# A change to a kernel

A Trainium2 kernel in Tile. Each change is traced through the code before it is run; then its result is given, and at the end why.

## The inputs

From the reference program:

~~~python
D_MODEL = 2048
BATCH = 1
SEQ = 512
DEPTH = 1
DEC_BATCH = 8
DEC_SEQ = 4
PAST_LEN = 2048
PAGE_SIZE = 128
A_HEADS = 8
A_KV_HEADS = 4
A_HEAD_DIM = 128
A_WIDTH = A_HEADS * A_HEAD_DIM
A_KV_WIDTH = A_KV_HEADS * A_HEAD_DIM
IDX_HEADS = 16
IDX_DIM = 64
TOPK_MAX = 256
Q_BLOCK = 128
ROPE_THETA = 10000.0
CHUNK = 128
B_GROUPS = 8
B_GROUP_DIM = 128
B_WIDTH = B_GROUPS * B_GROUP_DIM
N_MEM = 256
M_HEADS = 4
M_HEAD_DIM = 256
M_WIDTH = M_HEADS * M_HEAD_DIM
EPS = 1e-6
SPLIT_SIZES = (A_WIDTH, A_KV_WIDTH, A_KV_WIDTH, IDX_HEADS * IDX_DIM, IDX_DIM, IDX_HEADS, A_WIDTH,
               B_WIDTH, B_WIDTH, B_WIDTH,
               M_WIDTH, M_WIDTH,
               D_MODEL, D_MODEL, D_MODEL)
D_IN = sum(SPLIT_SIZES)
kernel_name = "hybrid_dsa_chunkmlp_memxattn_step"
_gather_rows = jax.vmap(lambda rows, idx: rows[idx])
_first_inputs = setup_inputs
_narrow_inputs = setup_inputs
~~~

The reference program's inputs, by name, type and shape:

~~~text
x_prompt: float32 [1, 512, 2048]
x_sample: float32 [8, 4, 2048]
cache_k: float32 [160, 128, 4, 128]
cache_v: float32 [160, 128, 4, 128]
cache_kidx: float32 [160, 128, 64]
cache_mem_k: float32 [8, 256, 4, 256]
cache_mem_v: float32 [8, 256, 4, 256]
page_table: int32 [8, 16]
mem_prompt: float32 [1, 256, 2048]
g_pre: float32 [2048]
w_in: float32 [2048, 15440]
g_q: float32 [128]
g_k: float32 [128]
g_mq: float32 [256]
g_mk: float32 [256]
g_mem: float32 [2048]
w_mem_kv: float32 [2048, 2048]
g_sgu: float32 [1024]
w_s: float32 [8, 128, 128]
b_s: float32 [8, 128]
w_pa: float32 [1024, 2048]
w_pb: float32 [1024, 2048]
w_pc: float32 [1024, 2048]
w_out: float32 [2048, 2048]
~~~

## The kernel

This version passes the check below. Parts that the changes do not touch are left out, as marked.

~~~python
from collections import deque
from contextlib import ExitStack
import concourse.bass as bass
import concourse.tile as tile
from concourse import mybir
from concourse._compat import with_exitstack
F32 = mybir.dt.float32
F32R = mybir.dt.float32r
BF16 = mybir.dt.bfloat16
I32 = mybir.dt.int32
U32 = mybir.dt.uint32
AF = mybir.ActivationFunctionType
OP = mybir.AluOpType
AX = mybir.AxisListType
PSUM = bass.MemoryType.PSUM
DRAM = bass.MemoryType.DRAM
D = 2048
KT = 16
TP = 512
NS = 32
T = TP + NS
TH = T // 2
EPS = 1e-6
MASKED = -2.0e38
TAKEN = -3.0e38
SA = 128.0 ** -0.5
SC = 256.0 ** -0.5
PW = 512
NRAW = 6
NW = 4
NZ = 3
NG = 5
SLACK = 0.1
R1, R2 = 16, 0
PM = 0.5
A1, A2, A3 = 2.0, 2.0, 3.0
C_AQ, C_AK, C_AV, C_AQI, C_AKI = 0, 1024, 1536, 2048, 3072
C_AG, C_BU, C_BV, C_BG, C_CQ, C_CG, C_RA, C_RB, C_RC = (
    3152, 4176, 5200, 6224, 7248, 8272, 9296, 11344, 13392)
class Engine:
    def __init__(self, flow, engine, key):
        self.flow, self.engine, self.key = flow, engine, key
    def __getattr__(self, op):
        f = getattr(self.engine, op)
        def call(*args, **kwargs):
            r = f(*args, **kwargs)
            self.flow.enter(self.key, op, args, kwargs)
            return r
        return call
class Flow:
    def __init__(self):
        self.t = dict.fromkeys(("pe", "act", "dve", "pool", "sp", "hwdge", "dma"), 0.0)
        self.ready, self.used, self.by, self.tags = {}, {}, {}, {}
        self.table, self.last = None, {}
    def tile(self, pool, shape, dt, name, tag=None, bufs=None):
        ap = pool.tile(shape, dt, name=name, tag=tag or name, bufs=bufs)
        tn = ap.tensor
        seen = self.tags.setdefault(tn.tag, [])
        n = bufs or tn.bufs or tn.tag_meta.bufs
        if len(seen) >= n:
            self.ready[tn.name] = self.used.get(seen[-n], 0.0)
        seen.append(tn.name)
        return ap
    def sooner(self, a, b, margin):
        now = self.t["pe"]
        return max(self.t[a], now) + margin <= max(self.t[b], now)
    def due(self, *aps):
        return max(self.ready.get(a.tensor.name, 0.0) for a in aps) + SLACK
    def part(self, ap, time):
        self.ready[ap.tensor.name] = time
    def enter(self, key, op, args, kwargs):
        aps = []
        for x in list(args) + list(kwargs.values()):
            if isinstance(x, bass.AP):
                aps.append(x)
            elif isinstance(x, bass.IndirectOffsetOnAxis):
                aps.append(x.ap)
        out = kwargs.get("out", args[0] if args else None)
        outs = [a for a in (out, kwargs.get("accum_out")) if isinstance(a, bass.AP)]
        ins = [a for a in aps if not any(a is o for o in outs)]
        start = self.t[key]
# ... lines 82 to 97 left out
        for a in ins:
            m = 1
            for d in a.shape[1:]:
                m *= d
            if key != "pe":
                n = max(n, m)
        if key == "pe":
            if op == "transpose":
                c = 0.109
# ... lines 107 to 110 left out
            else:
                c = max(n / 600, 0.03)
        elif "dma" in op:
            size = 4 * n * out.shape[0]
            if key == "pool":
                self.t[key] = start + 1.1
                start += 1.7
            else:
                self.t[key] = start + 0.05
                self.t["hwdge"] = max(start, self.t["hwdge"]) + 0.475
                start = self.t["hwdge"] + 0.65
            self.t["dma"] = max(start, self.t["dma"]) + size / 360e3
            end = self.t["dma"] + 1.0
            for a in aps:
                self.used[a.tensor.name] = max(self.used.get(a.tensor.name, 0.0), end)
            for a in outs:
                self.ready[a.tensor.name] = end
                self.by[a.tensor.name] = "dma"
            return
        elif key == "act":
            c = n / 1200 + (0.19 if "accum_out" in kwargs else 0.09)
            func = args[2] if op == "activation" else None
            if func in (AF.Exp, AF.Sigmoid) and func != self.table:
# ... lines 134 to 153 left out
    def log(self, *what):
        pass
    def _stall(self, side, main):
        pass
    def _awake(self, s):
        w = s[1]
        return w is None or (w() if callable(w) else w <= self.t["pe"] + 0.05)
    def _step(self, s):
        try:
            s[1] = next(s[0])
            return True
        except StopIteration:
            return False
    def run(self, main, side):
        side = [[g, None] for g in side]
        main = [main, None]
        while main or side:
# ... lines 171 to 183 left out
            if not moved:
                self._stall(side, main)
                times = [s[1] for s in side + ([main] if main else []) if not callable(s[1])]
                self.t["pe"] = max(self.t["pe"] + 0.05, min(times)) if times else self.t["pe"] + 0.5
                self.idle = getattr(self, "idle", 0) + (0 if times else 1)
                assert self.idle < 20000, "no stream can go on"
def halves(ap):
    return ap.rearrange("p (a b) -> p a b", a=2)
@with_exitstack
def decoder_step(
    ctx: ExitStack, tc: tile.TileContext,
    x_prompt, x_sample, cache_k, cache_v, cache_kidx, cache_mem_k, cache_mem_v, page_table,
    mem_prompt, g_pre, w_in, g_q, g_k, g_mq, g_mk, g_mem, w_mem_kv, g_sgu, w_s, b_s,
    w_pa, w_pb, w_pc, w_out, rope_tab,
    y_prompt, y_sample, k_prompt, v_prompt, kidx_prompt, mem_k_prompt, mem_v_prompt,
    k_sample, v_sample, kidx_sample, chunk_v_sample,
):
    nc = tc.nc
    flow = Flow()
    V, S, G, PE, SP = (Engine(flow, e, k) for e, k in (
        (nc.vector, "dve"), (nc.scalar, "act"), (nc.gpsimd, "pool"), (nc.tensor, "pe"), (nc.sync, "sp")))
    due = flow.due
    xp = x_prompt.rearrange("b s d -> (b s) d")
    xs = x_sample.rearrange("b t d -> (b t) d")
    mem = mem_prompt.rearrange("b s d -> (b s) d")
    yp = y_prompt.rearrange("b s d -> (b s) d")
    ys = y_sample.rearrange("b t d -> (b t) d")
    consts = ctx.enter_context(tc.tile_pool(name="consts", bufs=1))
    wp = ctx.enter_context(tc.tile_pool(name="wp", bufs=NW))
    big = ctx.enter_context(tc.tile_pool(name="big", bufs=2))
    small = ctx.enter_context(tc.tile_pool(name="small", bufs=4))
    zp = ctx.enter_context(tc.tile_pool(name="zp", bufs=2, space=PSUM))
    sp = ctx.enter_context(tc.tile_pool(name="sp", bufs=1, space=PSUM))
    dram = ctx.enter_context(tc.tile_pool(name="dram", bufs=1, space=DRAM))
    ctx.enter_context(tc.manual_schedule())
    def scratch(name, shape):
        return dram.tile(shape, F32, name=name)
# ... lines 221 to 242 left out
    def sm(shape, name, dt=F32, bufs=None):
        return flow.tile(small, shape, dt, name, bufs=bufs)
    def psum_tile(tag):
        return flow.tile(sp, [128, 512], F32, tag, bufs=2 if tag == "pa" else 1)
    def psum(tag):
        t = psum_tile(tag)
        yield due(t)
        return t
    def bcast(dst, src_ap, n, parts=128):
        SP.dma_start(dst, bass.AP(tensor=src_ap.tensor, offset=src_ap.offset, ap=[[0, parts], [1, n]]))
    ident = consts.tile([128, 128], F32, name="ident")
    warm = consts.tile([128, 1], F32, name="warm")
    G.memset(warm, 0.0)
    S.activation(warm, warm, AF.Identity, scale=1.0)
# ... lines 257 to 259 left out
    junks = deque(consts.tile([128, 256], BF16, name="junk_v%d" % i) for i in range(4))
    def junk(p, n):
        junks.rotate()
        return junks[0][:p, :n]
    junk_a = consts.tile([128, 128], BF16, name="junk_a")
    gT = consts.tile([128, 18], F32, name="gT")
    GMQ = 16
    def rsqrt(ss, n, p, w, name="rsq"):
        v, i, y, t = (sm([128, 8], name + x, dt, bufs=2)[:p, :w]
                      for x, dt in (("v", F32), ("i", I32), ("y", F32), ("t", F32)))
        V.tensor_scalar(v, ss, 1.0 / n, EPS, op0=OP.mult, op1=OP.add)
        V.tensor_scalar(i, v.bitcast(I32), 1, None, op0=OP.logical_shift_right)
        V.tensor_scalar(i, i, -1.0, 1597463007.0, op0=OP.mult, op1=OP.add)
        cur = i.bitcast(F32)
        for _ in range(3):
            V.tensor_mul(t, cur, cur)
            V.scalar_tensor_tensor(t, t, -0.5, v, op0=OP.mult, op1=OP.mult)
            V.scalar_tensor_tensor(y, t, 1.5, cur, op0=OP.add, op1=OP.mult)
            cur = y
        return y
    def split_from(hi, lo, src):
        S.copy(hi, src)
        V.tensor_sub(lo, src, hi)
    def mm3(out, a, b, start=True, stop=True):
        PE.matmul(out, a[0], b[0], start=start, stop=False)
        PE.matmul(out, a[0], b[1], start=False, stop=False)
        PE.matmul(out, a[1], b[0], start=False, stop=stop)
    def tr(out, in_):
        p = in_.shape[0]
        PE.transpose(out, in_, ident[:p, :p])
    class Unit:
        def __init__(self, parts, emit, done, cond=None, after=None):
            self.parts, self.emit, self.done, self.cond, self.after = parts, emit, done, cond, after
    class Weights:
        def __init__(self):
            self.parts, self.raw, self.hl, self.loaded, self.used = [], {}, {}, 0, 0
        def add(self, units):
            for u in units:
                u.first = len(self.parts)
                self.parts += u.parts
        def load(self):
            if self.loaded < len(self.parts):
                src, k, n = self.parts[self.loaded]
                raw = flow.tile(wp, [128, PW], F32, "raw", bufs=NRAW)
                SP.dma_start(raw[:, :k * n].rearrange("p (k n) -> p k n", k=k), src)
                self.raw[self.loaded] = raw[:, :k * n], k
                self.loaded += 1
        def stream(self):
            i = 0
            while i < len(self.parts):
# ... lines 310 to 314 left out
                n = raw.shape[-1]
                pool = ep if i < len(mem_units) * 16 and i % 2 else wp
                hi, lo = (flow.tile(pool, [128, PW], F32R, x, bufs=4)[:, :n] for x in ("whi", "wlo"))
                S.copy(hi, raw)
# ... lines 319 to 322 left out
    def project(units):
        for u in units:
            if u.cond:
                yield u.cond
            z = flow.tile(zp, [128, 2, 512], F32, "z")
            for h in range(len(u.parts)):
                i = u.first + h
                yield lambda: i in weights.hl
                hl = weights.hl.pop(i)
                yield due(*hl)
                yield from u.emit(z, h, hl)
                weights.used += 1
            if u.after:
                yield u.after
            r = u.done(z)
            if r is not None:
                yield from r
            yield None
    def columns(w, c0, m, kts, rhs, done, cond=None, ready=None, over=None):
        n = PW // 128
        parts = [(w[h * n * 128:(h + 1) * n * 128, c0:c0 + m].rearrange("(k p) c -> p k c", p=128), n, m)
                 for h in range(kts // n)]
        def emit(z, h, hl):
            for kk in range(n):
                kt = h * n + kk
                if ready and not ready(kt)():
                    yield ready(kt)
                xh, xl = rhs(kt)
                if ready:
                    yield due(xl)
                for wt, xt in ((0, 0), (0, 1), (1, 0)):
                    for a in range(2):
                        PE.matmul(z[:m, a, :TH], hl[wt][:, kk, :], (xh, xl)[xt][:, a * TH:(a + 1) * TH],
                                  start=(kt == 0 and wt + xt == 0), stop=(kt == kts - 1 and wt == 1))
                if over:
                    over()
                if kk % 2 == 1:
                    yield
        return Unit(parts, emit, lambda z: done(z[:, :, :TH]), cond)
    early = ExitStack()
    ep = early.enter_context(tc.tile_pool(name="early", bufs=1))
    grows = ep.tile([18, 128], F32, name="grows")
    memT = [ep.tile([128, KT, 256], F32R, name="memT%d" % i) for i in range(2)]
    hT = [flow.tile(big, [128, KT, T], F32R, "x35") for i in range(2)]
    gmk_b = ep.tile([128, 256], F32, name="gmk_b")
    gB = ep.tile([128, D], F32, name="gB")
    flags = {}
    def have(*names):
        return lambda: all(n in flags for n in names)
    def xin():
        return flow.tile(ep, [128, D], F32, "xin", bufs=2)
    def sumsq_rows(src, n, p):
        jk = flow.tile(ep, [128, D], BF16, "junk", bufs=1)
        ss = sm([128, 1], "ss")
        S.activation(jk[:p], src, AF.Square, accum_out=ss[:p])
        return ss[:p]
    def early_stream():
        rows = []
        rows = [xin(), xin()]
        arrive = {}
        for q in range(4):
            cs = slice(q * 512, (q + 1) * 512)
            for t in range(2):
                SP.dma_start(rows[t][:, cs], mem[t * 128:(t + 1) * 128, cs])
                arrive[t, q] = due(rows[t]) - SLACK
            if q == 0:
                SP.dma_start(grows[0:16], g_mem.rearrange("(k p) -> k p", p=128))
                SP.dma_start(grows[16:18], g_mq.rearrange("(k p) -> k p", p=128))
            weights.load()
            if q % 2 == 0:
                weights.load()
        bcast(gB, g_pre, D)
        bcast(gmk_b, g_mk, 256)
        tags = ("pa", "pa", "pp", "ps")
        n = 0
        for q in range(4):
            for t in range(2):
                flow.part(rows[t], arrive[t, q])
                yield due(rows[t])
                tp = yield from psum(tags[n % 3])
                n += 1
                for kk in range(4):
                    kt = q * 4 + kk
                    tr(tp[:, kk * 128:(kk + 1) * 128], rows[t][:, kt * 128:(kt + 1) * 128])
                if n == 1:
                    gps = psum_tile("ps")
                    yield due(grows)
                    tr(gps[:, :18], grows)
                    V.tensor_copy(gT, gps[:, :18])
                yield due(tp)
                for m in range(2):
                    for kk in range(4):
                        kt = q * 4 + kk
                        src = tp[:, kk * 128:(kk + 1) * 128]
                        gcol = gT[:, kt:kt + 1]
                        hi, lo = (x[:, kt, t * 128:(t + 1) * 128] for x in memT)
                        if m == 0:
                            S.activation(hi, src, AF.Identity, scale=gcol)
                        else:
                            V.scalar_tensor_tensor(lo, src, gcol, hi, op0=OP.mult, op1=OP.subtract)
            flags["mem%d" % q] = 1
        for t in range(2):
            ss = sumsq_rows(rows[t], D, 128)
            flags["memrs%d" % t] = rsqrt(ss, D, 128, 1, "mrs%d" % t)
        flags["mem"] = 1
        xrows = {}
        def fetch(t):
            if t < 5:
                p = 128 if t < 4 else NS
                xt = xin()
                SP.dma_start(xt[:p], xp[t * 128:(t + 1) * 128] if t < 4 else xs)
                xrows[t] = xt, p
        def scale(t):
            xt, p = xrows[t]
            yield due(xt)
            r = rsqrt(sumsq_rows(xt[:p], D, p), D, p, 1)
            for q in range(2):
                cs = slice(q * 1024, (q + 1) * 1024)
                V.scalar_tensor_tensor(xt[:p, cs], xt[:p, cs], r, gB[:p, cs], op0=OP.mult, op1=OP.mult)
                yield None
        fetch(0)
        fetch(1)
        yield from scale(0)
        for t in range(5):
            xt, p = xrows.pop(t)
            if t < 4:
                yield from scale(t + 1)
            for q in range(4):
                yield due(xt)
                tp = yield from psum(tags[n % 4])
                n += 1
                for kk in range(4):
                    kt = q * 4 + kk
                    tr(tp[:, kk * 128:kk * 128 + p], xt[:p, kt * 128:(kt + 1) * 128])
                yield due(tp)
                src = tp.rearrange("p (k t) -> p k t", k=4)[:, :, :p]
                split_from(hT[0][:, q * 4:q * 4 + 4, t * 128:t * 128 + p],
                           hT[1][:, q * 4:q * 4 + 4, t * 128:t * 128 + p], src)
            fetch(t + 2)
        flags["h"] = 1
    def h_rhs(kt):
        return hT[0][:, kt, :], hT[1][:, kt, :]
    mem_jobs = deque()
    def mem_stream():
        for _ in range(4):
            yield lambda: mem_jobs
            c, mos = mem_jobs.popleft()
            for t in range(2):
                mo = mos[t]
                if c < 2:
                    ss = sm([128, 2], "ss2")
                    for hh in range(2):
                        part = mo[:, hh * 256:(hh + 1) * 256]
                        V.scalar_tensor_tensor(junk(128, 256), part, 1.0, part, op0=OP.mult, op1=OP.mult,
                                               accum_out=ss[:, hh:hh + 1])
                    r = rsqrt(ss, 256, 128, 2)
                    for hh in range(2):
                        part = mo[:, hh * 256:(hh + 1) * 256]
                        V.scalar_tensor_tensor(part, part, r[:, hh:hh + 1], gmk_b, op0=OP.mult, op1=OP.mult)
                yield due(mo)
                rows = slice(t * 128, (t + 1) * 128)
                dst = (mem_k_prompt if c < 2 else mem_v_prompt).rearrange("b s h d -> (b s) (h d)")
                cc = slice((c % 2) * 512, (c % 2) * 512 + 512)
                SP.dma_start(dst[rows, cc], mo)
                SP.dma_start((mk_d if c < 2 else mv_d)[rows, cc], mo)
    def mem_unit(c):
        n = PW // 512
        parts = [(w_mem_kv[h * n * 128:(h + 1) * n * 128, c * 512:(c + 1) * 512].rearrange("(k p) c -> p k c", p=128),
                  n, 512) for h in range(KT // n)]
        def emit(z, h, hl):
            for kk in range(n):
                kt = h * n + kk
                while "mem%d" % (kt // 4) not in flags:
                    yield have("mem%d" % (kt // 4))
                for t in range(2):
                    a = [m[:, kt, t * 128:(t + 1) * 128] for m in memT]
                    mm3(z[:, t, :], a, (hl[0][:, kk, :], hl[1][:, kk, :]), start=kt == 0, stop=kt == KT - 1)
                yield
        def done(z):
            mos = []
            for t in range(2):
                mo = flow.tile(ep, [128, 512], F32, "mo", bufs=4)
                S.activation(mo, z[:, t, :], AF.Identity, scale=flags["memrs%d" % t])
                mos.append(mo)
            mem_jobs.append((c, mos))
        return Unit(parts, emit, done, after=have("mem"))
# ... lines 509 to 511 left out
    def zfree():
        return live[0] < NZ
    def keep_z(job, m=128):
        def done(z):
            zc = flow.tile(mpool["z"], [128, T], F32, "zc", bufs=NZ)
            S.copy(halves(zc[:m]), z[:m])
            live[0] += 1
            jobs.append(job(zc))
        return done
    def r_done(n, f):
        def done(z):
            sg = flow.tile(mpool["r"], [128, T], F32, "rz", bufs=1)
            S.activation(halves(sg), z, AF.Sigmoid)
            SP.dma_start(r_d[n][f * 128:(f + 1) * 128, :], sg)
        return done
    def in_unit(c0, job, m=128):
        return columns(w_in, c0, m, KT, h_rhs, keep_z(job, m), zfree)
# ... lines 529 to 532 left out
    JOB = {}
    def late(name, *a):
        return lambda zc: JOB[name](zc, *a)
    def with_r(unit, n=1):
        in_units.append(unit)
        for _ in range(n):
            if r_units:
                in_units.append(r_units.popleft())
    first = in_unit(C_AQI, late("qi", 0))
    first.cond = lambda: zfree() and "h" in flags
    in_units.append(first)
    for m in range(1, 8):
# ... lines 545 to 573 left out
    def o_rhs(n):
        return lambda k: o_parts[n, k]
    def o_ready(n):
        return lambda k: lambda: (n, k) in o_parts
    def o_over():
        freed[0] += 1
    freed = [0]
    def merge_done(n, f):
        def done(z):
            mstate["evac"](n, f, z)
        return done
# ... lines 585 to 589 left out
    out_units = [columns(w_out, f * 128, 128, KT, lambda k: (mT[0][:, k, :], mT[1][:, k, :]),
                         (lambda f: lambda z: mstate["out"](f, z))(f)) for f in range(KT)]
    weights.add(mem_units + in_units + tail_units + merge_units + out_units)
    wstream = weights.stream()
    class Until:
        def __init__(self, gen):
            self.gen, self.wait, self.over = gen, None, False
# ... lines 597 to 611 left out
    def phase_main(units, name):
        yield from project(units)
        ended[name] = 1
# ... lines 615 to 617 left out
    def pool(name):
        return side.enter_context(tc.tile_pool(name=name, bufs=1))
# ... lines 620 to 622 left out
    def TP_(name="tp", dt=F32):
        return flow.tile(tpool, [128, T], dt, name, tag="tp", bufs=4)
    def KK(name="kk", dt=F32R, n=512):
        return flow.tile(kpool, [128, T], dt, name, tag="kk", bufs=8)[:, :n]
    def PT(name="pt", dt=F32):
        return flow.tile(apool, [128, 512], dt, name, tag="pt", bufs=4)
    def PH(name="ph", dt=F32R):
        return flow.tile(apool, [128, 512], dt, name, tag="ph", bufs=4)
    def OT(name="ot"):
        return flow.tile(apool, [128, 256], F32, name, tag="ot", bufs=2)
    def TS(name="ts", dt=F32):
        return flow.tile(spool, [128, 512], dt, name, tag="ts", bufs=5)
    def RP(name="rp"):
        return flow.tile(rpool, [128, 2 * T], F32, name, tag="rp", bufs=2)
    def K1(shape, name, dt=F32):
        return flow.tile(keep, shape, dt, name)
    def v4(ap, a=4):
        return ap[:, :512].rearrange("p (a b) -> p a b", a=a)
# ... lines 641 to 651 left out
    sc = flow.tile(keep, [64, 1028], F32, "sc", bufs=1)
# ... lines 653 to 656 left out
    tab = {}
    def rope_rows(src, blk, cos, sin, p):
        sw = TP_("sw")
        for b in range(p // blk):
            o, i = b * blk, (b ^ 1) * blk
            S.copy(sw[o:o + blk], src[i:i + blk])
        V.tensor_mul(src[:p], src[:p], cos[:p])
        G.tensor_mul(sw[:p], sw[:p], sin[:p])
        yield due(sw)
        V.tensor_add(src[:p], src[:p], sw[:p])
    def sample_tr(src, n=128):
        tp = yield from psum("pp")
        tr(tp[:NS, :n], src[:n, TP:])
        yield due(tp)
        o = sm([NS, 128], "orow2", bufs=3)
        S.copy(o[:, :n], tp[:NS, :n])
        yield due(o)
        return o[:, :n]
    def prompt_tr(src, n=128):
        tp = yield from psum("pp")
        for t in range(4):
            tr(tp[:, t * n:(t + 1) * n], src[:n, t * 128:(t + 1) * 128])
        yield due(tp)
        return tp[:, :4 * n].rearrange("p (t c) -> p t c", t=4)
    def job_qi(zc, m):
        yield due(zc)
        yield from rope_rows(zc, 32, tab["cosi"], tab["sini"], 128)
        yield due(zc)
        SP.dma_start(qi_d[m * 128:(m + 1) * 128, :], zc)
        live[0] -= 1
        if m == 7:
            flags["qi"] = 1
    def job_ki(zc):
        yield due(zc)
# ... lines 691 to 703 left out
        SP.dma_start(w_d, wT[:NS, 4, :])
        flags["ki"] = 1
        tp = yield from prompt_tr(zc, 64)
        o = TP_("orow")
# ... lines 708 to 714 left out
    def rope_table(g):
        t = RP("rtab")[:, :1024].rearrange("p (k t c) -> p k t c", k=4, t=4)
        cs = TP_("cs")[:, :512].rearrange("p (i t c) -> p i t c", i=2, t=4)
        for i in range(2):
            SP.dma_start(cs[:, i], rope_tab[2 + i, :TP, :64].rearrange("(t p) c -> p t c", p=128))
        gb = sm([128, 128], "gb128", bufs=1)
        bcast(gb, g, 128)
        yield due(cs, gb)
        for k, (i, o) in enumerate(((0, 0), (1, 64), (0, 64), (1, 0))):
            V.tensor_mul(t[:, k], cs[:, i], gb[:, None, o:o + 64].to_broadcast([128, 4, 64]))
        return t
    def norm_rope(zc, tb):
        tp = yield from prompt_tr(zc)
        y = v4(TP_("y"))
        S.copy(y, tp)
        ss = sm([128, 4], "ss4", bufs=2)
        for t in range(4):
            S.activation(junk_a, y[:, t, :], AF.Square, accum_out=ss[:, t:t + 1])
        yield due(ss)
        r = rsqrt(ss, 128, 128, 4)
        for t in range(4):
            V.tensor_scalar(y[:, t, :], y[:, t, :], r[:, t:t + 1], None, op0=OP.mult)
# ... lines 737 to 746 left out
    def rows4(d):
        return d.rearrange("(t p) c -> p t c", p=128)
    def job_k(zc, g):
        if g == 0:
            tab["q"] = yield from rope_table(g_q)
            tab["k"] = yield from rope_table(g_k)
        yield due(zc)
        o2 = yield from sample_tr(zc)
        SP.dma_start(raw_d[:, 1024 + g * 128:1024 + (g + 1) * 128], o2)
        o = yield from norm_rope(zc, tab["k"])
        live[0] -= 1
        SP.dma_start(kcols[:, :, g * 128:(g + 1) * 128], o)
        SP.dma_start(rows4(k_d)[:, :, g * 128:(g + 1) * 128], o)
    def job_v(zc, g):
        yield due(zc)
        o2 = yield from sample_tr(zc)
        SP.dma_start(v_sample.rearrange("b s h d -> (b s) (h d)")[:, g * 128:(g + 1) * 128], o2)
        SP.dma_start(vs_d[:, g * 128:(g + 1) * 128], o2)
        tp = yield from prompt_tr(zc)
        live[0] -= 1
        o = v4(TP_("vrow"))
        S.copy(o, tp)
        yield due(o)
        SP.dma_start(vcols[:, :, g * 128:(g + 1) * 128], o)
        SP.dma_start(rows4(v_d)[:, :, g * 128:(g + 1) * 128], o)
    def job_q(zc, h):
        yield due(zc)
        o2 = yield from sample_tr(zc)
        SP.dma_start(raw_d[:, h * 128:(h + 1) * 128], o2)
        o = yield from norm_rope(zc, tab["q"])
        live[0] -= 1
        SP.dma_start(rows4(q_d)[:, :, h * 128:(h + 1) * 128], o)
        if h % 2:
            flags["kvq%d" % (h // 2)] = 1
    def job_cq(zc, h, dt):
        yield due(zc)
# ... lines 783 to 785 left out
        for t in range(4):
            S.activation(junk_a, tp[:, t, :], AF.Square, accum_out=ssc[dt][:, t:t + 1])
        SP.dma_start(cq_d[(2 * h + dt) * 128:(2 * h + dt + 1) * 128, :], zc[:, :TP])
        live[0] -= 1
        if dt:
            ss = sm([128, 4], "ssc", bufs=1)
            V.tensor_add(ss, ssc[0], ssc[1])
            r = rsqrt(ss, 256, 128, 4)
            V.tensor_scalar(cms[:, h, :], r, SC, None, op0=OP.mult)
            flags["cq%d" % h] = 1
    ssc = [K1([128, 4], "ssc%d" % i) for i in range(2)]
    def job_bv(zc, g):
        yield due(zc)
        gc = slice(g * 128, (g + 1) * 128)
        o2 = yield from sample_tr(zc)
        SP.dma_start(bv_d[TP:, gc], o2)
        S.activation(junk_a[:NS], o2, AF.Square, accum_out=ssq[:NS, 4, g:g + 1])
        tp = yield from prompt_tr(zc)
        live[0] -= 1
        o = v4(TP_("bvrow"))
        S.copy(o, tp)
        for t in range(4):
            S.activation(junk_a, o[:, t, :], AF.Square, accum_out=ssq[:, t, g:g + 1])
        yield due(o)
        SP.dma_start(bvd[:, :, gc], o)
        if g == 7:
            flags["bv"] = 1
    mix = {}
    def job_bu(zc, g):
        yield have("mix%d" % g)
        mix[g] = s = TP_("mix")
        SP.dma_start(s, mix_d[g * 128:(g + 1) * 128, :])
        yield due(zc, s)
        V.tensor_mul(s, zc, s)
        live[0] -= 1
    def silu_times(zc, o, dst):
        sg = TP_("sg")
        S.activation(sg, zc, AF.Sigmoid)
        V.tensor_mul(o, o, zc)
        yield due(sg)
        V.tensor_mul(o, o, sg)
        live[0] -= 1
        yield due(o)
        SP.dma_start(dst, o)
    def job_bg(zc, g):
        yield due(zc)
        yield from silu_times(zc, mix.pop(g), gb_d[g * 128:(g + 1) * 128, :])
    def job_gate(zc, f, o_d, g_d, *ready):
        yield have(*ready)
        o = TP_("ol")
        rows = slice(f * 128, (f + 1) * 128)
        SP.dma_start(o, o_d[rows, :])
        yield due(zc, o)
        yield from silu_times(zc, o, g_d[rows, :])
    JOB.update(qi=job_qi, ki=job_ki, k=job_k, v=job_v, q=job_q, cq=job_cq, bv=job_bv, bu=job_bu, bg=job_bg,
               gate=job_gate)
    def post_stream():
        t = RP("itab")
        for i, n in enumerate(("cosi", "sini")):
            tab[n] = t[:, i * T:(i + 1) * T]
            SP.dma_start(tab[n], rope_tab_i[i])
        while True:
            yield lambda: jobs or "in" in ended
            if not jobs:
                return
            yield from jobs.popleft()
    rope_tab_i = rope_tab.rearrange("a t c -> a (t c)")[:2].rearrange("a (p t) -> a p t", p=128)
    def page_rows():
# ... lines 854 to 860 left out
        V.tensor_scalar(pio, pio, 7, None, op0=OP.bitwise_and)
        piof = sm([128, 1], "piof", bufs=1)
        V.tensor_scalar(piof, pio, 4.0, None, op0=OP.mult)
        ptf = sm([128, 8], "ptf", bufs=1)
        V.tensor_scalar(ptf, ptb, 32.0, piof, op0=OP.mult, op1=OP.add)
        idx = sm([128, 4, 8], "kgi", U32, 1)
        for c in range(4):
            V.tensor_scalar(idx[:, c, :], ptf, float(c), None, op0=OP.add)
        yield due(idx)
        return idx
    def sample_index():
# ... lines 872 to 874 left out
        got = {}
        def fetch(n):
            if n < len(order):
                c, pr = order[n]
                kg = TS("kg")
                for e in range(2):
                    G.indirect_dma_start(out=kg[:, e * 256:(e + 1) * 256], out_offset=None, in_=kidx_rows,
                                         in_offset=bass.IndirectOffsetOnAxis(
                                             ap=idx[:, c, 2 * pr + e:2 * pr + e + 1], axis=0))
                got[n] = kg
        wz = sm([128, 4, NS], "wz", bufs=1)
# ... lines 886 to 896 left out
        for n in range(4):
            fetch(n)
        yield have("qi", "ki")
        qs0 = PT("qs0").rearrange("p (j t) -> p j t", j=16)
# ... lines 901 to 906 left out
        for hf in range(2):
            ph = slice(hf * 64, hf * 64 + 64)
            for bq in range(2):
                qz = v4(PT("qz"))
# ... lines 911 to 922 left out
        def weigh(acc, dots, n, pr):
            rh, rl = PH("rh")[:, :n], PH("rl")[:, :n]
            S.activation(rh, dots, AF.Relu)
            V.scalar_tensor_tensor(rl, dots, 0.0, rh, op0=OP.max, op1=OP.subtract)
            yield due(rl)
            mm3(acc, (wzh[:, pr, :], wzl[:, pr, :]), (rh, rl), start=pr == 0, stop=pr == 3)
        for n, (c, pr) in enumerate(order):
# ... lines 930 to 936 left out
            yield due(tp)
            fetch(n + 4)
            kh, kl = PH("kh"), PH("kl")
            split_from(kh, kl, tp)
            yield due(kl)
            dots = yield from psum("pa")
            for hf in range(2):
                for e in range(2):
                    es = slice(e * 256, (e + 1) * 256)
                    mm3(dots[:, hf * 256:(hf + 1) * 256], qss[hf, 2 * pr + e], (kh[:, es], kl[:, es]),
                        start=e == 0, stop=e == 1)
# ... lines 948 to 964 left out
        V.memset(sc[:32, 1024:], TAKEN)
        V.tensor_reduce(sc[32:, 1024:], nb.rearrange("q (b t) -> q t b", b=8), axis=AX.X, op=OP.max)
        flags["sidx"] = 1
    def prompt_index():
        G.memset(selb[0], 0.0)
# ... lines 970 to 972 left out
        got = {}
        def fetch(n):
            if n < len(order):
                blk, j0 = order[n]
                qd = v4(PT("qd"))
                for e in range(2):
                    SP.dma_start(qd[e * 64:(e + 1) * 64], qsv[:, j0:j0 + 4, blk * 128:(blk + 1) * 128])
                got[n] = qd
        fetch(0)
        for n, (blk, j0) in enumerate(order):
            nk = (blk + 1) * 128
# ... lines 984 to 988 left out
            V.tensor_sub(qsp[64:], qd[64:], qsp[64:])
            fetch(n + 1)
            yield due(qsp)
            def dots(jj):
                s = yield from psum("pa")
                PE.matmul(s[:, :nk], qsp[:, jj, :], kih[:, :nk], start=True, stop=False)
                PE.matmul(s[:, :nk], qsp[:, jj, :], kil[:, :nk], start=False, stop=True)
                return s
            nxt = yield from dots(0)
            for jj in range(4):
# ... lines 999 to 1007 left out
                else:
                    V.scalar_tensor_tensor(acc, r[:, :nk], wT[:, blk, j:j + 1], acc, op0=OP.mult, op1=OP.add)
            if j0 == 12:
                G.affine_select(out=acc[:, blk * 128:], in_=acc[:, blk * 128:], pattern=[[-1, 128]],
                                compare_op=OP.is_ge, fill=MASKED, base=0, channel_multiplier=1)
                flags["pidx%d" % blk] = 1
    def idle(ahead):
        return lambda: flow.t["dve"] <= flow.t["pe"] + ahead
    def prompt_choice():
        for blk in range(1, 4):
            yield have("pidx%d" % blk)
            acc = selb[blk]
            yield due(acc)
            for r in range(16):
                m8 = sm([128, 8], "m8", bufs=2)
                V.max(out=m8, in_=acc)
                V.match_replace(out=acc, in_to_replace=m8, in_values=acc, imm_value=TAKEN)
                yield idle(A2)
            V.tensor_scalar(acc, acc, -2.5e38, -1e30, op0=OP.is_gt, op1=OP.mult)
            flags["sel%d" % blk] = 1
    def sample_stream():
        yield from sample_choice()
        yield from sample_work()
    def softmax_rows(p_ap, mx, scale):
        nm = sm([128, 1], "nm")
        if isinstance(scale, float):
            V.tensor_scalar(nm, mx, -scale, None, op0=OP.mult)
        else:
            V.tensor_scalar(nm, mx, scale, -1.0, op0=OP.mult, op1=OP.mult)
        s_ = sm([128, 1], "sm")
        S.activation(p_ap, p_ap, AF.Exp, bias=nm, scale=scale, accum_out=s_)
        ri = sm([128, 1], "ri")
        V.reciprocal(ri, s_)
        V.tensor_scalar(p_ap, p_ap, ri, None, op0=OP.mult)
    def attend(g):
# ... lines 1043 to 1062 left out
        for blk in range(4):
            nk = (blk + 1) * 128
            cols = slice(blk * 128, (blk + 1) * 128)
            ss = []
            for r in range(2):
                s = yield from psum("pa")
                mm3(s[:, :nk], [x[:, cols] for x in qq[r]], [x[:, :nk] for x in kk])
                ss.append(s)
            pts = []
            for r in range(2):
                yield due(ss[r])
                pt = PT()
                mx = sm([128, 1], "mx")
                V.tensor_tensor_reduce(pt[:, :nk], ss[r][:, :nk], selb[blk], 1.0, TAKEN, OP.add, OP.max, mx)
                softmax_rows(pt[:, :nk], mx, SA)
                pts.append(pt)
# ... lines 1079 to 1101 left out
            SP.dma_start(oa_d.rearrange("(h d) t -> d h t", d=128)[:, 2 * g:2 * g + 2, cols],
                         ot.rearrange("p (r q) -> p r q", r=2))
        flags["att%d" % g] = 1
    def mem_attend(h):
        raws = []
# ... lines 1107 to 1135 left out
        for b2 in range(2):
# ... lines 1137 to 1145 left out
            mx = sm([128, 2], "mx2", bufs=2)
            V.tensor_reduce(mx, pt.rearrange("p (b m) -> p b m", b=2), axis=AX.X, op=OP.max)
            for bb in range(2):
                softmax_rows(pt[:, bb * 256:(bb + 1) * 256], mx[:, bb:bb + 1],
# ... lines 1150 to 1171 left out
            for dt in range(2):
                SP.dma_start(oc_d[(2 * h + dt) * 128:(2 * h + dt + 1) * 128, b2 * 256:(b2 + 1) * 256], ots[dt])
        flags["matt%d" % h] = 1
    def mixing():
        gs_b, bs_b = (RP(n)[:, :1024].rearrange("p (g c) -> p g c", g=8) for n in ("gs_b", "bs_b"))
        bcast(gs_b.rearrange("p g c -> p (g c)"), g_sgu, 1024)
        bcast(bs_b.rearrange("p g c -> p (g c)"), b_s, 1024)
        vrs = sm([128, 8], "vrs", bufs=1)
        yield have("bv")
        yield due(ssq)
        for p, t0, t1 in ((128, 0, 4), (NS, 4, 5)):
            ss = sm([128, 4], "ssb", bufs=1)
            V.tensor_reduce(ss[:p, :t1 - t0], ssq[:p, t0:t1, :], axis=AX.X, op=OP.add)
            V.tensor_copy(vrs[:p, t0:t1], rsqrt(ss[:p, :t1 - t0], 1024, p, t1 - t0))
        cvs = chunk_v_sample.rearrange("b t g d -> (b t) (g d)")
        spread = sm([4, 8, 4], "spread", bufs=1)
# ... lines 1188 to 1194 left out
        got = {}
        def fetch(g):
            if g < 8:
                gc = slice(g * 128, (g + 1) * 128)
                vr, v2, wt = v4(PT("vr")), sm([NS, 128], "v2", bufs=2), PT("wt")[:, :128]
                SP.dma_start(vr, bvd[:, :, gc])
                SP.dma_start(v2, bv_d[TP:, gc])
                SP.dma_start(wt, w_s[g])
                got[g] = vr, v2, wt
        fetch(0)
        for g in range(8):
            gc = slice(g * 128, (g + 1) * 128)
            vr, v2, wt = got.pop(g)
            yield due(vr, v2, wt, gs_b, bs_b)
            G.affine_select(out=wt, in_=wt, pattern=[[-1, 128]], compare_op=OP.is_ge, fill=0.0,
                            base=0, channel_multiplier=1)
            fetch(g + 1)
            for t in range(4):
                V.scalar_tensor_tensor(vr[:, t, :], vr[:, t, :], vrs[:, t:t + 1], gs_b[:, g, :],
# ... lines 1214 to 1247 left out
            SP.dma_start(mix_d[gc, :], out)
            flags["mix%d" % g] = 1
        flags["mixed"] = 1
    def att_stream():
        yield from sample_index()
        yield from prompt_index()
        yield have("kvq3")
        yield from mixing()
        for g in range(4):
            yield from attend(g)
        for h in range(4):
            yield from mem_attend(h)
    def sample_choice():
# ... lines 1261 to 1274 left out
        V.tensor_copy(row, best[32:, ::-1])
        V.tensor_scalar(off, sidx[32:, ::-1], 1024.0, None, op0=OP.add)
        V.tensor_copy(key, sidx[:NS])
        V.tensor_tensor(eq, best[:NS], row, op=OP.is_ge)
# ... lines 1279 to 1288 left out
        SP.dma_start(ptq, bass.AP(tensor=page_table.tensor, offset=page_table.offset, ap=[[16, 8], [0, 4], [1, 16]]))
# ... lines 1290 to 1292 left out
        for p in range(16):
# ... lines 1294 to 1296 left out
            yield idle(2.0)
        V.scalar_tensor_tensor(row, row, 128.0, off, op0=OP.mult, op1=OP.add)
        V.tensor_scalar(eq, pgf, 16.0, -1e30, op0=OP.is_equal, op1=OP.mult)
        for dst, rw in ((gidx, row), (smask, eq)):
# ... lines 1301 to 1305 left out
            V.tensor_copy(dst, tp[:, :2 * NS].rearrange("p (h i) -> p h i", h=2))
        add = sm([NS, 4], "add4", bufs=1)
        for t in range(4):
            V.scalar_tensor_tensor(junk(NS, 256), key, float(2048 + t), key, op0=OP.is_equal, op1=OP.mult,
                                   accum_out=add[:, t:t + 1])
        V.tensor_scalar(add, add, 1.0, -1e30, op0=OP.is_lt, op1=OP.mult)
        nm = sm([NS, NS], "nm32", bufs=1)
        V.tensor_copy(nm.rearrange("p (b t) -> p b t", b=8), add[:, None, :].to_broadcast([NS, 8, 4]))
        G.affine_select(out=nm, in_=nm, pattern=[[-4, 8], [0, 4]], compare_op=OP.is_ge, fill=-1e30,
                        base=0, channel_multiplier=1)
# ... lines 1316 to 1319 left out
        for gq in range(2):
            src = nm_d[gq * 16:(gq + 1) * 16, :]
            SP.dma_start(nmask[:, gq, :], bass.AP(tensor=src.tensor, offset=src.offset, ap=[[NS, 16], [0, 8], [1, NS]]))
    def cache_rows(cache):
        return cache.rearrange("n s h d -> (n s) (h d)")
    def fours(n):
        if n % 2:
            return [TS("v4") for c in range(4)]
        return [t[:, e * 512:(e + 1) * 512] for t in (RP("v4"), RP("v4")) for e in range(2)]
    def sample_norm(src_d, heads, hd, g, dsts, rope, then=None):
        gb = TS("gbs")[:NS, :hd]
        bcast(gb, g, hd, NS)
        per = 512 // hd
        for c in range(0, heads, per):
# ... lines 1334 to 1336 left out
            yield due(x, gb)
            ss = sm([NS, 4], "sns", bufs=1)[:, :per]
            for h in range(per):
                V.scalar_tensor_tensor(junk(NS, hd), xv[:, h, :], 1.0, xv[:, h, :], op0=OP.mult, op1=OP.mult,
                                       accum_out=ss[:, h:h + 1])
            r = rsqrt(ss, hd, NS, per)
            for h in range(per):
                V.scalar_tensor_tensor(xv[:, h, :], xv[:, h, :], r[:, h:h + 1], gb, op0=OP.mult, op1=OP.mult)
            o = x
            if rope:
# ... lines 1347 to 1349 left out
                ct, st = (rope[:, i, None, :].to_broadcast([NS, 4, 64]) for i in range(2))
                for a, b, op in ((0, 64, OP.subtract), (64, 0, OP.add)):
                    V.tensor_mul(ov[:, :, a:a + 64], xv[:, :, a:a + 64], ct)
                    V.tensor_mul(u, xv[:, :, b:b + 64], st)
# ... lines 1354 to 1364 left out
    hold = {}
    def sample_softmax(src, groups, scale, dst, new=None, new_dst=None):
        for gq in range(groups):
            yield due(src)
            tp = yield from psum("ps")
            for h in range(2):
                tr(tp[:, h * 128:(h + 1) * 128], src[:, h, gq * 128:(gq + 1) * 128])
            yield due(tp)
            pt = TS("spt")[:, :288 if new is not None else 256]
# ... lines 1374 to 1376 left out
            mx = sm([128, 1], "mx")
            V.tensor_reduce(mx, pt, axis=AX.X, op=OP.max)
            softmax_rows(pt, mx, scale)
            yield due(pt)
# ... lines 1381 to 1391 left out
    def out_features(o, pick):
        oc = TS("oc")
        S.copy(oc, o)
        yield due(oc)
        tp = yield from psum("ps")
        for k in range(4):
            tr(tp[:, k * 128:(k + 1) * 128], oc[:, k * 128:(k + 1) * 128])
        yield due(tp)
        for k in range(4):
            d, s = pick(k, tp[:, k * 128:(k + 1) * 128])
            V.tensor_copy(d, s)
    def sample_work():
        yield have("kvq3")
        cs = sm([NS, 2, 64], "css", bufs=1)
        for i in range(2):
            SP.dma_start(cs[:, i], rope_tab[2 + i, TP:, :64])
        yield due(cs)
        qz = flow.tile(spool, [128, 1024], F32, "qbc", bufs=2).rearrange("p (g i h) -> p g i h", g=4, h=8)
        G.memset(qz, 0.0)
        yield from sample_norm(raw_d[:, 1024:], 4, 128, g_k, (k_sample.rearrange("b s h d -> (b s) (h d)"),), cs,
                               lambda h: kTs[:, h, :])
        yield from sample_norm(raw_d, 8, 128, g_q, (qs_d,), cs, lambda h: qz[:, h // 2, :, h])
        yield due(kTs, qz, nmask)
        tp = yield from psum("ps")
# ... lines 1416 to 1421 left out
        hd = flow.tile(keep, [128, 2048], F32, "hold", tag="sc", bufs=1)
# ... lines 1423 to 1429 left out
        def dots(k_ap, q_ap, dst, heads, width):
            for h in range(heads):
                V.scalar_tensor_tensor(junk(128, width), k_ap(h), 1.0, q_ap(h), op0=OP.mult, op1=OP.mult,
                                       accum_out=dst(h))
        kgat = {}
        def kfetch(n):
            if n < 2 * NS:
                kgat[n] = TS("kgat")
                G.indirect_dma_start(out=kgat[n], out_offset=None, in_=cache_rows(cache_k),
                                     in_offset=bass.IndirectOffsetOnAxis(ap=gidx[:, n % 2, n // 2:n // 2 + 1], axis=0))
        qbs = {}
        def fetch_qb(i):
            if i < NS:
                qb = flow.tile(spool, [128, 1024], F32, "qbc", bufs=2)
                bcast(qb, qs_d[i:i + 1, :], 1024)
                qbs[i] = qb
        for n in range(NG):
# ... lines 1447 to 1459 left out
        def vfetch(n):
            if n < 16:
                vfour[n] = fours(n)
                for c in range(4):
                    G.indirect_dma_start(out=vfour[n][c], out_offset=None, in_=cache_rows(cache_v),
                                         in_offset=bass.IndirectOffsetOnAxis(
                                             ap=gidx[:, n % 2, n // 2 * 4 + c:n // 2 * 4 + c + 1], axis=0))
        yield have("mixed")
        vfetch(0)
        pz = [flow.tile(spool, [128, 1024], F32, "qbc", bufs=2).rearrange("p (h i c) -> p h i c", h=2, i=16)
# ... lines 1470 to 1500 left out
        SP.dma_start(oa_d.rearrange("(h d) t -> d h t", d=128)[:, :, TP:], hold["oaS"])
        flags["oa"] = 1
        yield have("cq3")
        yield from sample_norm(cqr_d, 4, 256, g_mq, (cqs_d,), None)
        got = {}
        mitems = [(b, x) for b in range(8) for x in range(2)]
        def fetch_m(n):
            if n < len(mitems):
                b, x = mitems[n]
                ks = []
                for mt in range(2):
                    k_ = TS("kc")
                    SP.dma_start(k_.rearrange("p (h d) -> p h d", h=2),
                                 cache_mem_k[b, mt * 128:(mt + 1) * 128, 2 * x:2 * x + 2, :])
                    ks.append(k_)
                got[n] = ks
        fetch_m(0)
        qn = [(b, x, t) for b, x in mitems for t in range(0, 4, 2)]
        def fetch_q(n):
            if n < len(qn):
                b, x, t = qn[n]
                qb = flow.tile(spool, [128, 1024], F32, "qbc", bufs=2)
                for e in range(2):
                    bcast(qb[:, e * 512:(e + 1) * 512], cqs_d[b * 4 + t + e:b * 4 + t + e + 1, x * 512:(x + 1) * 512], 512)
                got["q", n] = qb
# ... lines 1526 to 1544 left out
        def mvfetch(n):
            if n < 8:
                vfour[n] = fours(n)
                bq, hh, mt = n // 4, n // 2 % 2, n % 2
                for c in range(4):
                    SP.dma_start(vfour[n][c].rearrange("p (h d) -> p h d", h=2),
                                 cache_mem_v[bq * 4 + c, mt * 128:(mt + 1) * 128, 2 * hh:2 * hh + 2, :])
# ... lines 1552 to 1573 left out
    mg = ctx.enter_context(tc.tile_pool(name="mg", bufs=1))
    mpool["r"] = mg
    macc = mg.tile([128, KT, T], F32, name="macc")
    mT += [flow.tile(big, [128, KT, T], F32R, "x35") for i in range(2)]
    NO = 10
    def MG(name):
        return flow.tile(mg, [128, 640], F32, name, tag="mgt", bufs=4)
    rg = {}
    rlist = [(n, f) for n in "bca" for f in range(KT)]
    def fetch_r(k):
        if k < len(rlist):
            n, f = rlist[k]
            sg = MG("rg")[:, :T]
            SP.dma_start(sg, r_d[n][f * 128:(f + 1) * 128, :])
            rg[n, f] = sg
    xr = {}
    def fetch_x(f):
        if f < KT:
            x = MG("xr").rearrange("p (t c) -> p t c", t=5)
            cc = slice(f * 128, (f + 1) * 128)
            SP.dma_start(x[:, :4, :], xp.rearrange("(t p) c -> p t c", p=128)[:, :, cc])
            SP.dma_start(x[:NS, 4, :], xs[:, cc])
            xr[f] = x
# ... lines 1597 to 1612 left out
    def out(f, z):
        yt = MG("yt")[:, :T]
        S.copy(halves(yt), z)
        outq.append((f, yt))
    mstate.update(evac=evac, out=out)
    def o_stream():
        order = [(n, g_d, k) for n, g_d in (("b", gb_d), ("c", gc_d), ("a", ga_d)) for k in range(8)]
        raws = {}
        def load(i):
            if i < len(order):
                raws[i] = raw = flow.tile(mg, [128, T], F32, "oraw", bufs=2)
                SP.dma_start(raw, order[i][1][order[i][2] * 128:(order[i][2] + 1) * 128, :])
        load(0)
        load(1)
        for i, (n, _, k) in enumerate(order):
            yield lambda: i < freed[0] + NO
            yield due(raws[i])
            hl = [flow.tile(mg, [128, T], F32R, x, bufs=NO) for x in ("oh", "ol")]
# ... lines 1631 to 1658 left out
_INS = ['x_prompt', 'x_sample', 'cache_k', 'cache_v', 'cache_kidx', 'cache_mem_k', 'cache_mem_v', 'page_table',
        'mem_prompt', 'g_pre', 'w_in', 'g_q', 'g_k', 'g_mq', 'g_mk', 'g_mem', 'w_mem_kv', 'g_sgu', 'w_s', 'b_s',
        'w_pa', 'w_pb', 'w_pc', 'w_out']
_OUTS = [((1, 512, 2048), 'float32'), ((8, 4, 2048), 'float32'), ((1, 512, 4, 128), 'float32'),
# ... lines 1663 to 1665 left out
def _rope_tables():
    import numpy as np
    pos = np.concatenate([np.arange(512), np.tile(2048 + np.arange(4), 8)]).astype(np.float32)
    out = np.zeros((4, 544, 128), np.float32)
    for i, half in ((0, 32), (2, 64)):
# ... lines 1671 to 1673 left out
        if i == 0:
            out[0] = np.tile(np.concatenate([c.T, c.T]), (2, 1)).reshape(544, 128)
            out[1] = np.tile(np.concatenate([-s.T, s.T]), (2, 1)).reshape(544, 128)
# ... lines 1677 to 1679 left out
def kernel(**inputs):
# ... lines 1681 to 1687 left out
    for name in _INS + ['rope_tab']:
        a = _rope_tables() if name == 'rope_tab' else _np.ascontiguousarray(inputs[name])
        arrays[f"in_{name}_dram"] = a
        args.append(nc.dram_tensor(f"in_{name}_dram", a.shape, _mybir.dt.from_np(a.dtype), kind="ExternalInput").ap())
    for i, (shape, dtype) in enumerate(_OUTS):
        dt = _mybir.dt.from_np(_np.dtype(dtype))
        args.append(nc.dram_tensor(f"out_{i}_dram", shape, dt, kind="ExternalOutput").ap())
# ... lines 1695 to 1699 left out
~~~

## The check

Each version is built for the chip and then run in the instruction-level simulator with its race detector on. The run must end, and the outputs must be finite and agree with the reference within bounds. A version can fail by a data race, a semaphore race, a deadlock, NaN or inf, wrong values, a read of memory that it has not written, or a refusal by the build. The simulator fills memory that was never written with NaN and refuses most reads of bytes that still belong to an earlier tile. Tile gives a tile its slot at its first write; tiles of one tag take their slots in the order in which the code first writes them, while other ready work may be reordered; a deadlock over slots is found when the kernel is built. The race detector takes semaphore waits and drains, with what follows from them, as order. Queue order serves between TensorE's matmuls and transposes, except in the row-tile case below; on another engine it does not order a compute instruction's write after an earlier compute instruction's read, whatever the distance. It also counts as data races, when nothing orders them, two engines on one PSUM bank and 32-partition quadrant, reads included; two matmuls from different row tiles of one tiling mode into one bank and quadrant; and two Pool instructions in which different Q7 cores both read or both write the same 16 partitions, the cores being counted from each operand's start partition. A wait on an engine's compute instruction covers its earlier compute instructions. Most reads of SBUF or PSUM bytes last written under another tensor's name are refused, padding included.

## Change 1, to the kernel above

~~~diff
--- before.py
+++ after.py
@@ -30,6 +30,7 @@
 NW = 4
 NZ = 3
 NG = 5
+CA, CD = 0.5, 1.5
 SLACK = 0.1
 R1, R2 = 16, 0
 PM = 0.5
@@ -371,11 +372,17 @@
         return lambda: all(n in flags for n in names)
     def xin():
         return flow.tile(ep, [128, D], F32, "xin", bufs=2)
-    def sumsq_rows(src, n, p):
-        jk = flow.tile(ep, [128, D], BF16, "junk", bufs=1)
-        ss = sm([128, 1], "ss")
-        S.activation(jk[:p], src, AF.Square, accum_out=ss[:p])
-        return ss[:p]
+    def calm(engine, ahead):
+        return lambda: flow.t[engine] <= flow.t["pe"] + ahead
+    def row_scale(src, p, name="rsq"):
+        ss = sm([128, 4], "ss")
+        for q in range(4):
+            yield calm("act", CA)
+            jk = flow.tile(ep, [128, 512], BF16, "junk", bufs=2)
+            S.activation(jk[:p], src[:, q * 512:(q + 1) * 512], AF.Square, accum_out=ss[:p, q:q + 1])
+        yield due(ss)
+        V.tensor_reduce(ss[:p, :1], ss[:p], axis=AX.X, op=OP.add)
+        return rsqrt(ss[:p, :1], D, p, 1, name)
     def early_stream():
         rows = []
         rows = [xin(), xin()]
@@ -391,8 +398,6 @@
             weights.load()
             if q % 2 == 0:
                 weights.load()
-        bcast(gB, g_pre, D)
-        bcast(gmk_b, g_mk, 256)
         tags = ("pa", "pa", "pp", "ps")
         n = 0
         for q in range(4):
@@ -422,26 +427,32 @@
                             V.scalar_tensor_tensor(lo, src, gcol, hi, op0=OP.mult, op1=OP.subtract)
             flags["mem%d" % q] = 1
         for t in range(2):
-            ss = sumsq_rows(rows[t], D, 128)
-            flags["memrs%d" % t] = rsqrt(ss, D, 128, 1, "mrs%d" % t)
+            flags["memrs%d" % t] = yield from row_scale(rows[t], 128, "mrs%d" % t)
         flags["mem"] = 1
         xrows = {}
         def fetch(t):
             if t < 5:
                 p = 128 if t < 4 else NS
                 xt = xin()
-                SP.dma_start(xt[:p], xp[t * 128:(t + 1) * 128] if t < 4 else xs)
+                for q in range(4):
+                    yield calm("dma", CD)
+                    cs = slice(q * 512, (q + 1) * 512)
+                    SP.dma_start(xt[:p, cs], xp[t * 128:(t + 1) * 128, cs] if t < 4 else xs[:, cs])
+                    if t == 0:
+                        bcast(gB[:, cs], g_pre[cs], 512)
                 xrows[t] = xt, p
         def scale(t):
             xt, p = xrows[t]
-            yield due(xt)
-            r = rsqrt(sumsq_rows(xt[:p], D, p), D, p, 1)
+            yield due(xt, gB)
+            r = yield from row_scale(xt[:p], p)
             for q in range(2):
                 cs = slice(q * 1024, (q + 1) * 1024)
                 V.scalar_tensor_tensor(xt[:p, cs], xt[:p, cs], r, gB[:p, cs], op0=OP.mult, op1=OP.mult)
                 yield None
-        fetch(0)
-        fetch(1)
+        yield from fetch(0)
+        yield calm("dma", CD)
+        bcast(gmk_b, g_mk, 256)
+        yield from fetch(1)
         yield from scale(0)
         for t in range(5):
             xt, p = xrows.pop(t)
@@ -458,7 +469,7 @@
                 src = tp.rearrange("p (k t) -> p k t", k=4)[:, :, :p]
                 split_from(hT[0][:, q * 4:q * 4 + 4, t * 128:t * 128 + p],
                            hT[1][:, q * 4:q * 4 + 4, t * 128:t * 128 + p], src)
-            fetch(t + 2)
+            yield from fetch(t + 2)
         flags["h"] = 1
     def h_rhs(kt):
         return hT[0][:, kt, :], hT[1][:, kt, :]
~~~

### Trace

1. The diff, hunk by hunk.
 - Constants `CA, CD = 0.5, 1.5` are added.
 - `sumsq_rows` is replaced by the generator `row_scale`: tag `ss` becomes [128, 4], tag `junk` becomes two [128, 512] BF16 slots, and there are four ACT squares, one DVE reduce and `rsqrt`.
 - Both broadcasts, `gB` and `gmk_b`, leave the place before the memory transposes.
 - `flags["memrs%d"]` now comes from `row_scale`.
 - `fetch` becomes a generator with four column quarters per x tile. For t = 0 each quarter of `gB` is loaded too.
 - `scale` waits on `due(xt, gB)` and uses `row_scale`.
 - `bcast(gmk_b, g_mk, 256)` now follows `fetch(0)`; every `fetch` call becomes `yield from`.

2. Space. The old `junk` slot was 2048 × 2 = 4096 bytes per partition. Two slots of 512 × 2 take 2048 bytes. `ss` grows by 12 bytes of payload per slot, less than any padding unit. No pressure arises.

3. `row_scale` values. For q = 0, `src[:, 0:512]` is squared and summed into `ss[:p, 0:1]`; q = 3 takes columns 1536:2048 into column 3. All four columns of `ss[:p]` are written before `V.tensor_reduce(ss[:p, :1], ss[:p], ...)`. For t = 4, p = 32, both squares and reduce cover 32 partitions, so no unwritten lane is read. Does the reduce harm itself, since its output is column 0 of its input? Each lane writes one result, available only after its fourth element has been consumed. `rsqrt(ss[:p, :1], D, p, 1, name)` then divides by 2048 as before. ACT to DVE and DVE to DVE dependencies go through tile `ss`, so the framework places the waits.

4. Lifetimes. Tag `ss` has four slots and each call takes one; two memory rows and five x rows make seven, each dead after its `rsqrt`. `junk` rotates between two slots with ACT as sole writer and no reader. On a strict FIFO engine a write after a write still gets a tracked wait. `mrs0` and `mrs1` have their own tags, so the long-lived scales are not overwritten by the x rows' `rsq` tiles.

5. `fetch` shapes. `xt[:p, cs]` is [128, 512] for t < 4 and [32, 512] for `xs[:, cs]`; both sides match. `bcast(gB[:, cs], g_pre[cs], 512)` uses the slice's offset, 0, 512, 1024, 1536, with `[[0, 128], [1, 512]]`. After t = 0 all 2048 columns of `gB` are written. `scale(0)` follows `yield from fetch(0)` in the same generator, so its reads of `gB` come after all four writes in code order. The completion wait is from the tracked dependency, which the Trainium skill's DMA page requires to be the full completion semaphore.

6. `xin` slots, two. `rows[0]` and `rows[1]` take them; `fetch(0)` takes slot 0 after the transposes and squares of `rows[0]` have been emitted. `fetch(1)` takes the other. In the loop at t = 0, `scale(1)` finds `xrows[1]`; `fetch(2)` runs after all transposes of tile 0. At t = 3, `fetch(5)` emits nothing and `scale(4)` already has its tile. At t = 4, `scale` is skipped. No slot cycle appears.

7. Can `calm` hang? It compares `flow.t[...]` with `flow.t["pe"]`. When nothing moves, `run` raises `t["pe"]`, by 0.5 if only callables remain, so a fixed engine time is overtaken. No accumulating PSUM tile of this stream is held across a `calm`: each `tp` is split before `fetch(t + 2)`. This closes on the printed `run` lines, part of which is left out.

8. `gmk_b` has a reader in another generator: `V.scalar_tensor_tensor(part, part, r[:, hh:hh + 1], gmk_b, ...)` in `mem_stream`, for c < 2. Who puts the write before that read? The old code emitted the broadcast before even the first memory transpose. The new code emits it after `flags["mem"] = 1`, four `calm("dma", CD)` yields, and a fifth.

9. Gates of the reader. Unit 0 has `after=have("mem")`, so `done` may run as soon as that flag is set. It writes `mo` and appends to `mem_jobs`. `mem_stream` yields on `mem_jobs` and then emits squares, `rsqrt` and the `gmk_b` multiplication with no further yield. No `due(gmk_b)` and no flag for it exists. `due` would only be a time estimate anyway. So between the flag and the broadcast the reader may be emitted first.

10. Is that window reached? Rough times from the printed model: a 256 KiB chunk takes 0.73 us of DMA time. Fourteen first chunks end near 11 us, so `mem3` falls near 14 us. Eight squares of 0.62 us, interleaved with weight copies, put `mem` near 20 us. Unit 0 has 16 parts of six matmuls with 512 columns; if these cost about 0.21 us each (the F32R cost may be among the left-out lines) it ends around 27 to 29 us.

11. The broadcast's side: each `fetch(0)` round adds two 256 KiB transfers, about 1.46 us plus roughly 1.2 us of issue lead, then must fall to a lead of 1.5 us. Weight loads, up to six raw slots, compete and can keep the lead above 1.5 us. Four rounds after 20 us put the broadcast at about 30 us or later. The reader would then be emitted first, with `gmk_b` never written under its name. If F32R matmuls are modelled slower, the order turns around. `stream`, `phase`, parts of `enter` and `run` are left out, so the estimate is not a proof.

12. What follows if the reader is first: no earlier write of `gmk_b` exists, so no slot or wait can serve the read; the later broadcast becomes a write after it. The multiplication takes bytes never written, which is met before a NaN can reach `mem_k_prompt`.

13. Weighing. Row sums, x quarters, `gB`, slots and `calm` loops close. The moved `gmk_b` broadcast has no ordering except modelled time, and the estimate leans towards the reader being emitted first. The forecast is a read of unwritten memory, with real doubt because the cost lines are partly unseen.

Verdict before the run: it reads memory that it has not written, or goes out of bounds (chance of passing: 40 in 100).

### Result

The version read memory that it had not written, or went out of bounds.

~~~text
RuntimeError: Attempt to read data for sbuf tensor gmk_b_123 (id: 19) accessed memory that's uninitialized
~~~

## Trying a fix

Steps 8, 9 and 12 found it: `gmk_b_123` (id 19) is the tile `gmk_b`, read by `mem_stream` once `flags["mem"]` lets unit 0 finish. The broadcast must be emitted before that flag, which also gates every later memory unit.

~~~diff
--- before.py
+++ after.py
@@ -429,4 +429,6 @@
         for t in range(2):
             flags["memrs%d" % t] = yield from row_scale(rows[t], 128, "mrs%d" % t)
+        yield calm("dma", CD)
+        bcast(gmk_b, g_mk, 256)
         flags["mem"] = 1
         xrows = {}
@@ -451,6 +453,4 @@
                 yield None
         yield from fetch(0)
-        yield calm("dma", CD)
-        bcast(gmk_b, g_mk, 256)
         yield from fetch(1)
         yield from scale(0)
~~~

Every `done` of a memory unit waits for `have("mem")`, and only `done` fills `mem_jobs`, so each `gmk_b` read now follows its write in code order and gets a tracked wait. The paced wait moves along with the broadcast and can only delay the flag; `run` advances the modelled PE time past it. No slot or byte is added. The remaining risk is a second fault from the changed timing, such as `rsq` tiles shared by interleaved streams. Chance of passing: 86 in 100.

The patched version passed the check.

The run confirms that the order closes the read; the patched version was not run on a chip. That `run` always gets past the paced wait rests partly on lines of `run` that are left out; the run that passed shows it for this kernel. The patch cures the fault and keeps the paced wait, giving up only the broadcast's place behind the first x tile, so the flag now waits for one `calm` more. "The broadcast must be emitted before that flag" is too strong: a flag of its own, set after the broadcast and awaited in `mem_stream` ahead of the read, would also order the two.

## Why change 1 failed

Tile draws dependencies from accesses already emitted, so a read is ordered after a write only if the write is emitted first; a later one merely becomes a write after that read. Before the change, the broadcast's early place, ahead of the memory transposes, protected the reader.

A chip would be harmed too (not run): the multiplication would scale the memory keys, which go to `mem_k_prompt`, by whatever bytes lay in SBUF.

The trace in hindsight. The forecast was right. Step 8 decided it, by asking who puts the `gmk_b` write before the reader in another generator; step 9 found only `flags["mem"]` between them.

The "Fourteen first chunks" of step 10 hold: the loops issue 4 × 2 = 8 memory quarters and 4 + 2 = 6 weight loads, each of 256 KiB, and the two `grows` loads beside them are small. The four rounds of step 11 hold as a count too: each `calm` precedes an issue, and the fifth `calm`, just before the broadcast, waits for the fourth round.

The times in steps 10 and 11 rested on left-out cost lines and were estimates; the result settles the order they left open, not the times.

To carry over. When a load is moved behind scheduling yields, list every reader of that tile in other generators and check that the code forces each one to be emitted after the load, for example through a flag or a queued job that follows the load, and does not leave that order to modelled time.
